# A change to a kernel

A Trainium2 kernel in Tile. Each change is traced through the code before it is run; then its result is given, and at the end why.

## The inputs

From the reference program:

~~~python
D_MODEL = 1024
BATCH = 1
SEQ = 1024
DEPTH = 1
GLA_HEADS = 4
GLA_HEAD_K = 64
GLA_HEAD_V = 128
GLA_DK = GLA_HEADS * GLA_HEAD_K
GLA_DV = GLA_HEADS * GLA_HEAD_V
GLA_GATE_RANK = 16
GLA_GATE_TAU = 16.0
GLA_CHUNK = 64
GLA_NORM_EPS = 1e-5
RWKV_HEADS = 8
RWKV_HEAD = 64
RWKV_DIM = RWKV_HEADS * RWKV_HEAD
RWKV_DECAY_RANK = 64
RWKV_ICLR_RANK = 64
RWKV_GATE_RANK = 128
RWKV_GN_EPS = 64e-5
ATT_HEADS = 8
ATT_HEAD = 64
ATT_DIM = ATT_HEADS * ATT_HEAD
DILATED_PATTERNS = ((128, 1), (512, 4), (2048, 16))
ATT_BLOCK = 128
N_BRANCH = 3
FFN_HIDDEN = -(-8 * D_MODEL // (3 * 256)) * 256
LN_EPS = 1e-5
DEEPNORM_ALPHA = (2 * DEPTH) ** 0.25
DEEPNORM_BETA = (8 * DEPTH) ** -0.25
GLA_WIDTHS = (GLA_DK, GLA_DK, GLA_DV, GLA_GATE_RANK, GLA_DV)
RWKV_WIDTHS = (RWKV_DIM, RWKV_DIM, RWKV_DIM, RWKV_DECAY_RANK, RWKV_ICLR_RANK, RWKV_GATE_RANK)
ATT_WIDTHS = (ATT_DIM, ATT_DIM, ATT_DIM)
RWKV_IN = sum(RWKV_WIDTHS)
D_IN = sum(GROUP_WIDTHS)
_first_inputs = setup_inputs
~~~

The reference program's inputs, by name, type and shape:

~~~text
x: float32 [1, 1024, 1024]
c: float32 [1, 1024]
w_ada: float32 [1, 1024, 6144]
b_ada: float32 [1, 6144]
w_in: float32 [1, 1024, 7952]
gla_w_alpha: float32 [1, 16, 256]
gla_b_alpha: float32 [1, 256]
gla_norm_g: float32 [1, 128]
rwkv_mu: float32 [1, 1792]
rwkv_w0: float32 [1, 512]
rwkv_w_up: float32 [1, 64, 512]
rwkv_a0: float32 [1, 512]
rwkv_a_up: float32 [1, 64, 512]
rwkv_g_up: float32 [1, 128, 512]
rwkv_k_k: float32 [1, 512]
rwkv_k_a: float32 [1, 512]
rwkv_r_k: float32 [1, 8, 64]
rwkv_gn_g: float32 [1, 512]
rwkv_gn_b: float32 [1, 512]
w_branch: float32 [1, 3, 512, 1024]
w_out: float32 [1, 1024, 1024]
ln1_g: float32 [1, 1024]
ln1_b: float32 [1, 1024]
ffn_w1: float32 [1, 1024, 5632]
ffn_w2: float32 [1, 2816, 1024]
ln2_g: float32 [1, 1024]
ln2_b: float32 [1, 1024]
~~~

## The kernel

This version passes the check below. Parts that the changes do not touch are left out, as marked.

~~~python
import math
from contextlib import ExitStack, contextmanager
import concourse.bass as bass
import concourse.tile as tile
from concourse import mybir
from concourse._compat import with_exitstack
from concourse.masks import make_identity
F32 = mybir.dt.float32
F32R = mybir.dt.float32r
I32 = mybir.dt.int32
AF = mybir.ActivationFunctionType
OP = mybir.AluOpType
PSUM = bass.MemoryType.PSUM
DRAM = bass.MemoryType.DRAM
P = 128
D = 1024
T = 1024
KT = D // P
NTT = T // P
HF = 512
CH = 64
NCH = T // CH
HID = 2816
NHB = HID // P
ALPHA = 2.0 ** 0.25
KAPPA = math.exp(-0.5)
LN2 = math.log(2.0)
HI = 100000
PF = (24, 24, 24, 29)
PIECES = ((0, 2), (2, 2), (4, 2), (6, 2))
MIX = (16, 3, 16, 8)
GATES_R, GATES_G, GATES_A = (4, 4, 5, 6), (0, 1), (0, 0, 0, 1)
G_Q, G_K, G_V, G_A, G_G = 0, 256, 512, 1024, 1040
R_0 = 1552
A_Q, A_K, A_V = 3344, 3856, 4368
GATE = 4880
@with_exitstack
def trunk(ctx: ExitStack, tc: tile.TileContext, a: dict, out: bass.AP, scratch: dict):
    nc = tc.nc
    PE, V, S, G = nc.tensor, nc.vector, nc.scalar, nc.gpsimd
    mm = PE.matmul
# ... lines 42 to 49 left out
    const = ctx.enter_context(tc.tile_pool(name="const", bufs=1))
    wpool = ctx.enter_context(tc.tile_pool(name="wpool", bufs=2))
    ident = const.tile([P, P], F32, name="ident")
    make_identity(nc, ident)
    bones = const.tile([P, P], F32, name="bones")
# ... lines 55 to 57 left out
    cen = const.tile([P, P], F32, name="cen")
    V.scalar_tensor_tensor(cen, bones, -1.0 / 64, ident, op0=OP.mult, op1=OP.add)
    ones = const.tile([P, P], F32, name="ones")
    V.memset(ones, 1.0)
    cst = const.tile([P, 8], F32, name="cst")
# ... lines 63 to 65 left out
    am_mask = const.tile([P, P], F32, name="am_mask")
    for q in range(2):
        r = slice(64 * q, 64 * q + 64)
        G.affine_select(out=am_mask[r, CH:P], in_=ones[r, 0:CH], pattern=[[1, CH]], compare_op=OP.is_ge,
                        fill=0.0, base=0, channel_multiplier=-1)
        G.affine_select(out=am_mask[r, 0:CH], in_=ones[r, 0:CH], pattern=[[1, CH]], compare_op=OP.is_gt,
                        fill=0.0, base=0, channel_multiplier=-1)
    col_of = {}
    cv = const.tile([P, P], F32, name="cv")
    def col(name, i=0):
        return cv[:, col_of[name] + i:col_of[name] + i + 1]
    dv = const.tile([P, 64], F32, name="dv")
    DV = {"omu": 0, "hw0": 14, "ha0": 18, "hka": 22, "omka": 26, "hng": 30}
    def dcol(name, i=0):
        return dv[:, DV[name] + i:DV[name] + i + 1]
    sh1 = const.tile([P, 8], F32, name="sh1")
    sc1 = const.tile([P, 8], F32, name="sc1")
    u2s = const.tile([P, 8], F32, name="u2s")
    u2b = const.tile([P, 8], F32, name="u2b")
    bada = const.tile([P, 48], F32, name="bada")
    def split(raw, hi, lo_):
        S.activation(hi, raw, AF.Copy)
        V.tensor_tensor(lo_, raw, hi.bitcast(F32), OP.subtract)
    def wblock(src, nk, pool=wpool):
        raw = pool.tile([P, nk, P], F32, name="wraw", tag="wraw")
        nc.sync.dma_start(raw, src.rearrange("(k p) c -> p k c", p=P))
        wh = pool.tile([P, nk, P], F32R, name="wh", tag="wh")
        wl = pool.tile([P, nk, P], F32R, name="wl", tag="wl")
# ... lines 94 to 102 left out
    def follow(marks, key):
        with ExitStack() as order:
            if key in marks:
                order.enter_context(tc.issue_after(marks[key]))
            yield
    first = {}
    last, dense_ins = [], []
    def dense(ps, wh, wl, uh, ul, nk, halves=(0, 1)):
        with ExitStack() as order:
            if len(last) > 3:
                order.enter_context(tc.issue_after(last[-1]))
            for k in range(nk):
                for w, u in ((wh, uh), (wh, ul), (wl, uh)):
                    for h in halves:
                        i = mm(ps[:, h * HF:(h + 1) * HF], w[:, k, :], u[k][h],
                               start=(k == 0 and w is wh and u is uh), stop=(k == nk - 1 and w is wl))
                        dense_ins.append(i.ins)
        last.append(i.ins)
    uctx = ExitStack()
    upool = uctx.enter_context(tc.tile_pool(name="upool", bufs=1))
    uh = [[upool.tile([P, HF], F32R, name=f"uh{k}{h}") for h in range(2)] for k in range(KT)]
    ul = [[upool.tile([P, HF], F32R, name=f"ul{k}{h}") for h in range(2)] for k in range(KT)]
    def ada(pool, col0, n, bufs):
        acc = None
        for k in range(KT):
            wt = pool.tile([P, n], F32, name="wada", bufs=bufs)
            nc.sync.dma_start(wt, w_ada[k * P:(k + 1) * P, col0:col0 + n])
            new = pool.tile([P, n], F32, name="acc" if k < KT - 1 else "sum", bufs=2 if k < KT - 1 else 2)
            if acc is None:
                V.tensor_scalar(new, wt, csil[:, k:k + 1], None, op0=OP.mult)
            else:
                V.scalar_tensor_tensor(new, wt, csil[:, k:k + 1], acc, op0=OP.mult, op1=OP.add)
            acc = new
        return acc
    def bcast(src, off, n):
        return bass.AP(tensor=src.tensor, offset=src.offset + off, ap=[[0, P], [1, n]])
    def half(h):
        return slice(h * HF, (h + 1) * HF)
    mix_ctx = ExitStack()
    gpool = uctx.enter_context(tc.tile_pool(name="gpool", bufs=2))
    psd = mix_ctx.enter_context(tc.tile_pool(name="psd", bufs=2, space=PSUM))
    def proj(c0, pool=None, psum=None, up=HI):
        with tc.high_priority(offset=up):
            wh, wl = wblock(w_in[:, c0:c0 + P], KT, pool or wpool)
        with tc.high_priority(offset=-HI - 64 * len(last)):
            ps = (psum or psd).tile([P, T], F32, name="psd", tag="psd")
            dense(ps, wh, wl, uh, ul, KT)
        return ps
    def shifted(blk, dst, **kw):
        ps = proj(R_0 + blk * P, **kw)
        with tc.high_priority(offset=HI):
            S.activation(dst, ps, AF.Identity, scale=dcol("omu", blk))
            V.scalar_tensor_tensor(dst[:, 1:T], ps[:, 0:T - 1], col("rwkv_mu", blk), dst[:, 1:T],
                                   op0=OP.mult, op1=OP.add)
    csil = const.tile([P, 8], F32, name="csil")
    with tc.tile_pool(name="p0", bufs=1) as p0, tc.tile_pool(name="ps0", bufs=2, space=PSUM) as ps0, \
            tc.tile_pool(name="ps1", bufs=1, space=PSUM) as ps1:
        rows = p0.tile([P, P], F32, name="rows")
        crow = p0.tile([56, P], F32, name="crow")
        at = 0
# ... lines 163 to 175 left out
        def load(k0, n):
            wq = p0.tile([P, KT, 2, 256], F32, name="wq", bufs=3)[:, :, :, 0:n * P]
            for k in range(0, KT, 4):
                for i in range(2):
                    nc.sync.dma_start(wq[:, k:k + 4, i, :], w_ada[
                        k * P:(k + 4) * P, i * D + k0 * P:i * D + (k0 + n) * P].rearrange("(k p) c -> p k c", p=P))
            xq = p0.tile([P, NTT, 256], F32, name="xq", bufs=3)[:, :, 0:n * P]
            nc.sync.dma_start(xq, x[:, k0 * P:(k0 + n) * P].rearrange("(t p) c -> p t c", p=P))
            return wq, xq
        with tc.high_priority(offset=3 * HI):
            ahead = [load(*PIECES[0])]
            pt = ps0.tile([P, 56], F32, name="pt", tag="t")
            PE.transpose(pt, crow, ident[0:56, 0:56])
            cth = const.tile([P, 8], F32, name="cth")
# ... lines 190 to 197 left out
        def modulation(j):
            wq, acc = ahead[j][0], None
            n = PIECES[j][1]
            for k in range(KT):
                new = p0.tile([P, 2, 256], F32, name="acc", bufs=3)[:, :, 0:n * P]
# ... lines 203 to 210 left out
        def finish(j, acc):
            k0, n = PIECES[j]
            pc = ps0.tile([P, 2, 2], F32, name="pc", tag="t")
            for i in range(2):
                for k in range(n):
                    mm(pc[:, i, k:k + 1], acc[:, i, k * P:(k + 1) * P], ones[:, 0:1], start=True, stop=True)
            V.tensor_tensor(sh1[:, k0:k0 + n], pc[:, 0, 0:n], bada[:, k0:k0 + n], OP.add)
            i = V.scalar_tensor_tensor(sc1[:, k0:k0 + n], pc[:, 1, 0:n], 1.0, bada[:, k0 + 8:k0 + 8 + n],
                                       op0=OP.add, op1=OP.add)
            first.setdefault("m", i.ins)
        def modulate(j):
            k0, n = PIECES[j]
            for k in range(k0, k0 + n):
                for h in range(2):
                    px = ps0.tile([P, 4, P], F32, name="px", tag="t")
                    for t in range(4):
                        PE.transpose(px[:, t, :], ahead[j][1][:, 4 * h + t, (k - k0) * P:(k - k0 + 1) * P], ident)
                    u = p0.tile([P, HF], F32, name="u", bufs=3)
# ... lines 229 to 249 left out
        pt = ps0.tile([P, P], F32, name="pt", tag="t")
# ... lines 251 to 260 left out
        with tc.high_priority(offset=HI):
            k0 = gpool.tile([P, T], F32, name="k0", tag="gate")
            shifted(4, k0, pool=p0, psum=ps1, up=2 * HI)
    psm = mix_ctx.enter_context(tc.tile_pool(name="psm", bufs=1, space=PSUM, reuse_waits="tile"))
    psc = mix_ctx.enter_context(tc.tile_pool(name="psc", bufs=2, space=PSUM, reuse_waits="tile"))
    psy = mix_ctx.enter_context(tc.tile_pool(name="psy", bufs=1, space=PSUM, reuse_waits="tile"))
    mixc_ctx = ExitStack()
    mixc = mixc_ctx.enter_context(tc.tile_pool(name="mixc", bufs=1, reuse_waits="tile"))
    reset = mixc.tile([P, NCH, CH], F32, name="reset")
# ... lines 270 to 273 left out
    def gate(count):
        for _ in range(min(count, len(gates))):
            g = gates.pop(0)
            ps = proj(GATE + g * P)
            th = gpool.tile([P, T], F32, name="gate", tag="gate")
            S.activation(th, ps, AF.Tanh, scale=0.5)
            nc.scalar.dma_start(scratch["gate"][g * P:(g + 1) * P, :], th)
    def rwkv():
        with ExitStack() as rc:
            t4 = rc.enter_context(tc.tile_pool(name="rw4", bufs=6, reuse_waits="tile"))
            bkp = rc.enter_context(tc.tile_pool(name="rwb", bufs=1, reuse_waits="tile"))
            early = rc.enter_context(tc.tile_pool(name="rw0", bufs=1, reuse_waits="tile"))
            two = rc.enter_context(tc.tile_pool(name="rw2", bufs=1, reuse_waits="tile"))
            one = rc.enter_context(tc.tile_pool(name="rw1", bufs=1, reuse_waits="tile"))
            tmp = rc.enter_context(tc.tile_pool(name="rwt", bufs=1, reuse_waits="tile"))
            ups = early.tile([P, RWKV], F32, name="ups")
            nc.scalar.dma_start(ups[0:64], a["rwkv_w_up"].rearrange("o k n -> (o k) n"))
            nc.scalar.dma_start(ups[64:128], a["rwkv_a_up"].rearrange("o k n -> (o k) n"))
            gup = one.tile([P, RWKV], F32, name="gup")
            nc.scalar.dma_start(gup, a["rwkv_g_up"].rearrange("o k n -> (o k) n"))
            lo = early.tile([P, T], F32, name="lo")
            shifted(12, lo, up=2 * HI)
            S.activation(lo[0:64], lo[0:64], AF.Tanh)
            glo = one.tile([P, T], F32, name="glo")
# ... lines 298 to 302 left out
    RWKV = 512
    def prep(hp, two, bkp, t4, ups, lo):
        cs = slice(hp * P, (hp + 1) * P)
        def t4t(name):
            return t4.tile([P, T], F32, name=name, tag="t")
        def v3(t):
            return t.rearrange("p (c t) -> p c t", t=CH)
        sg = t4t("sg")
        for h in range(2):
            pw = psm.tile([P, HF], F32, name="pw", tag="m")
            mm(pw, ups[0:64, cs], lo[0:64, half(h)], start=True, stop=True)
            S.activation(sg[:, half(h)], pw, AF.Tanh, bias=dcol("hw0", hp), scale=0.5)
        G.tensor_scalar(sg, sg, 0.5, 0.5, op0=OP.mult, op1=OP.add)
        cum = t4t("cum")
        V.tensor_tensor_scan(cum, reset, sg, 0.0, op0=OP.mult, op1=OP.add)
        E = t4.tile([P, NCH, CH + 1], F32, name="E", tag="t")
        G.memset(E[:, :, 0:1], 1.0)
        S.activation(E[:, :, 1:CH + 1], v3(cum), AF.Exp, scale=-KAPPA)
        dcys = two.tile([P, NCH], F32, name="dcys", bufs=2)
        V.tensor_copy(dcys[:, :, None], E[:, :, CH:CH + 1])
        Ei = t4t("Ei")
        S.activation(Ei, cum, AF.Exp, scale=KAPPA)
# ... lines 325 to 330 left out
        S.activation(kk, k, AF.Square, scale=col("rwkv_k_k", hp))
        ri = t4t("ri")
        for h in range(2):
            pk = psm.tile([P, HF], F32, name="pk", tag="m")
            mm(pk, bones, kk[:, half(h)], start=True, stop=True)
            V.tensor_scalar(ri[:, half(h)], pk, 1e-24, None, op0=OP.max)
        S.activation(ri, ri, AF.Ln, scale=2.0 ** 17)
        S.activation(ri, ri, AF.Exp, scale=-0.5, bias=c_kk)
        V.scalar_tensor_tensor(kk, k, col("rwkv_k_k", hp), ri, op0=OP.mult, op1=OP.mult)
        AR = two.tile([P, NCH, 2, CH], F32, name="AR", bufs=2)
        V.scalar_tensor_tensor(AR[:, :, 0, :], v3(kk), -1.0, E[:, :, 0:CH], op0=OP.mult, op1=OP.mult)
        th = t4t("th")
        for h in range(2):
            pa = psm.tile([P, HF], F32, name="pa", tag="m")
# ... lines 345 to 349 left out
        BK = bkp.tile([P, NCH, 2, CH], F32, name="BK")
        V.scalar_tensor_tensor(th, th, 1.0, kk, op0=OP.add, op1=OP.mult)
# ... lines 352 to 360 left out
        bv = two.tile([P, T], F32, name="bv")
        for h in range(2):
            pb = psm.tile([P, HF], F32, name="pb", tag="m")
            mm(pb, bones, rk[:, half(h)], start=True, stop=True)
            V.tensor_tensor(bv[:, half(h)], pb, v[:, half(h)], OP.mult)
        gate(GATES_R[hp])
        back = 48 * (GATES_R[hp] - 3) - PF[hp]
        return AR, BK, bv, v, dcys, len(dense_ins) - back
    def core(hp, two, tmp, t4, gup, glo, AR, BK, bv, v, dcys, behind):
        cs = slice(hp * P, (hp + 1) * P)
        def among(n):
            return tc.issue_after(dense_ins[min(behind + n, len(dense_ins) - 1)])
        BKT = two.tile([P, NCH, P], F32, name="BKT")
        for g in range(4):
            pt = psc.tile([P, 4, P], F32, name="pt", tag="m")
            for j in range(4):
                PE.transpose(pt[:, j, :], BK[:, 4 * g + j].rearrange("p a b -> p (a b)"), ident)
            S.activation(BKT[:, 4 * g:4 * g + 4, :], pt, AF.Copy)
        UV = two.tile([P, NCH, P], F32, name="UV")
        for g in range(2):
            pt = psc.tile([P, 4, P], F32, name="pt", tag="m")
            for j in range(4):
                mm(pt[:, j, :], v[:, (4 * g + j) * P:(4 * g + j + 1) * P], cen, start=True, stop=True)
            S.activation(UV[64:128, 8 * g:8 * g + 8:2, :], pt[0:64], AF.Copy)
            V.tensor_copy(UV[64:128, 8 * g + 1:8 * g + 8:2, :], pt[64:128])
        AM = two.tile([P, 32, P], F32, name="AM")
        am4 = am_mask[:, None, :].to_broadcast([P, 4, P])
        for g in range(8):
            pm = psc.tile([P, 4, P], F32, name="pm", tag="m")
            for j in range(4):
                hd, c = divmod(4 * g + j, 16)
                hr = slice(64 * hd, 64 * hd + 64)
                mm(pm[:, j, :], BK[hr, c].rearrange("p a b -> p (a b)"), AR[hr, c].rearrange("p a b -> p (a b)"),
                   start=True, stop=True)
            V.tensor_tensor(AM[:, 4 * g:4 * g + 4, :], pm, am4, OP.mult)
        X = t4.tile([64, 32, 32], F32, name="X", tag="t")
        for q in range(2):
            b = slice(32 * q, 32 * q + 32)
            V.transpose(X[b], AM[b, :, b].rearrange("p n t -> p t n"))
        TI = t4.tile([64, 32, 32], F32, name="TI", tag="t")
        G.memset(TI, 0.0)
        G.memset(TI.rearrange("p i j -> p (i j)")[:, 0:1024:33], 1.0)
        tw = t4.tile([64, 32 * 32], F32, name="tw", tag="t")
        for s in range(31):
            ni, nj = 31 - s, s + 1
            t3 = tw[:, 0:ni * nj].rearrange("p (i j) -> p i j", j=nj)
            V.tensor_tensor(t3, X[:, s + 1:32, s:s + 1].to_broadcast([64, ni, nj]),
                            TI[:, s:s + 1, 0:nj].to_broadcast([64, ni, nj]), OP.mult)
            V.tensor_tensor(TI[:, s + 1:32, 0:nj], TI[:, s + 1:32, 0:nj], t3, OP.add)
        TN = t4.tile([32, 32, 32], F32, name="TN", tag="t")
        V.transpose(TN.rearrange("p n j -> p j n"), TI[0:32].rearrange("p i j -> p j i"))
        FS = t4.tile([64, 32, 32], F32, name="FS", tag="t")
        for g in range(2):
            pf = psc.tile([64, 16, 32], F32, name="pf", tag="m")
            for j in range(16):
                n = 16 * g + j
                with among(n // MIX[0]):
                    mm(pf[32:64, j, :], AM[0:32, n, 32:64], TN[:, n, :], start=True, stop=True,
                       tile_position=(0, 32))
            S.activation(FS[32:64, 16 * g:16 * g + 16, :], pf[32:64], AF.Copy)
        TT = AM[0:64, :, 0:64]
        for q in range(2):
            b = slice(32 * q, 32 * q + 32)
            V.transpose(TT[b, :, b].rearrange("p n t -> p t n"), TI[b])
        for g in range(4):
            pa = psc.tile([P, 4, CH], F32, name="pav", tag="m")
            for j in range(4):
                c = 4 * g + j
                for hd in range(2):
                    hr = slice(64 * hd, 64 * hd + 64)
                    with among(32 // MIX[0] + c // MIX[3]):
                        mm(pa[hr, j, :], AM[64:128, 16 * hd + c, 0:64], UV[64:128, c, hr], start=True, stop=True)
            S.activation(UV[0:64, 4 * g:4 * g + 4, 0:64], pa[0:64], AF.Copy)
            V.tensor_copy(UV[0:64, 4 * g:4 * g + 4, 64:128], pa[64:128])
        for g in range(2):
            pf = psc.tile([64, 16, 32], F32, name="pf", tag="m")
            for j in range(16):
                n = 16 * g + j
                with among(32 // MIX[0] + NCH // MIX[3] + MIX[1] + n // MIX[2]):
                    mm(pf[0:32, j, :], FS[32:64, n, :], TT[32:64, n, 32:64], start=True, stop=True,
                       tile_position=(32, 0))
            S.activation(TT[0:32, 16 * g:16 * g + 16, 32:64], pf[0:32], AF.Copy)
        states = [two.tile([P, P], F32, name=f"st{i}") for i in range(2)]
        for st in states:
            G.memset(st, 0.0)
        Sst = None
        for c in range(NCH):
            W = UV[0:64, c, :]
            if Sst is not None:
                W = tmp.tile([64, P], F32, name="W", bufs=2)
                pw = psc.tile([P, CH], F32, name="pw2", tag="m")
                for hd in range(2):
                    hr = slice(64 * hd, 64 * hd + 64)
                    mm(pw[hr], AR[hr, c, 0, :], Sst[hr, hr], start=True, stop=True)
                for hd in range(2):
                    hr = slice(64 * hd, 64 * hd + 64)
                    V.tensor_tensor(W[:, hr], pw[hr], UV[0:64, c, hr], OP.add)
            pu = psc.tile([P, CH], F32, name="pu", tag="m")
            for hd in range(2):
                hr = slice(64 * hd, 64 * hd + 64)
                mm(pu[hr], TT[:, 16 * hd + c, :], W[:, hr], start=True, stop=True)
            for hd in range(2):
                hr = slice(64 * hd, 64 * hd + 64)
                S.activation(UV[0:64, c, hr], pu[hr], AF.Copy)
            if c < NCH - 1:
                pst = psc.tile([P, CH], F32, name="pst", tag="m")
                for hd in range(2):
                    hr = slice(64 * hd, 64 * hd + 64)
                    mm(pst[hr], BKT[:, c, hr], UV[:, c, hr], start=True, stop=True)
                Snew = states[c % 2]
                if Sst is not None:
                    sd = tmp.tile([P, CH], F32, name="sd", bufs=2)
                for hd in range(2):
                    hr = slice(64 * hd, 64 * hd + 64)
                    dcy = dcys[hr, c:c + 1]
                    if Sst is None:
                        V.tensor_scalar(Snew[hr, hr], pst[hr], dcy, None, op0=OP.mult)
                    else:
                        G.tensor_scalar(sd[hr], Sst[hr, hr], dcy, 1.0, op0=OP.mult, op1=OP.mult)
                        V.scalar_tensor_tensor(Snew[hr, hr], pst[hr], dcy, sd[hr], op0=OP.mult, op1=OP.add)
            if c % 8 == 0:
                py = psy.tile([P, 8, CH], F32, name="py", tag="y")
            if Sst is not None:
                mm(py[:, c % 8, :], Sst, AR[:, c, 1, :], start=True, stop=False)
            for hd in range(2):
                hr = slice(64 * hd, 64 * hd + 64)
                mm(py[hr, c % 8, :], UV[:, c, hr], AM[:, 16 * hd + c, 64:128], start=Sst is None,
                   stop=True)
            if c < NCH - 1:
                Sst = Snew
            if c % 8 == 7:
                h = c // 8
                hs = half(h)
                yc = py.rearrange("p a b -> p (a b)")
                sq = tmp.tile([P, HF], F32, name="sq")
                S.activation(sq, yc, AF.Square, scale=0.125)
                pvr = psc.tile([P, HF], F32, name="pvr", tag="m")
                mm(pvr, bones, sq, start=True, stop=True)
                S.activation(sq, pvr, AF.Ln, bias=c_gneps)
                S.activation(sq, sq, AF.Exp, scale=-0.5)
                yn = tmp.tile([P, HF], F32, name="yn")
                V.tensor_tensor(yn, yc, sq, OP.mult)
                S.activation(yn, yn, AF.Identity, scale=col("rwkv_gn_g", hp), bias=col("rwkv_gn_b", hp))
                G.tensor_tensor(yn, yn, bv[:, hs], OP.add)
                pg = psc.tile([P, HF], F32, name="pg", tag="m")
                mm(pg, gup[:, cs], glo[:, hs], start=True, stop=True)
                V.tensor_tensor(yn, pg, yn, OP.mult)
                nc.scalar.dma_start(scratch["o_b"][cs, hs], yn)
    def gla(lr):
        with ExitStack() as rc:
            one = rc.enter_context(tc.tile_pool(name="gl1", bufs=1, reuse_waits="tile"))
            tmp = rc.enter_context(tc.tile_pool(name="glt", bufs=1, reuse_waits="tile"))
            late = rc.enter_context(tc.tile_pool(name="gll", bufs=1, reuse_waits="tile"))
            raw = one.tile([P, KT, 16], F32, name="garaw")
            nc.scalar.dma_start(raw, w_in[:, G_A:G_A + 16].rearrange("(k p) c -> p k c", p=P))
            ghl = one.tile([P, KT, P], F32R, name="ghl")
            V.memset(ghl.bitcast(F32), 0.0)
            S.activation(ghl[:, :, 0:16], raw, AF.Copy)
            V.tensor_tensor(ghl[:, :, 16:32], raw, ghl[:, :, 0:16].bitcast(F32), OP.subtract)
            gh = one.tile([P, KT, P], F32R, name="gh")
            V.memset(gh.bitcast(F32), 0.0)
            S.activation(gh[:, :, 0:16], raw, AF.Copy)
            pga = psd.tile([P, T], F32, name="pga", tag="psd")
            for k in range(KT):
                for w, u in ((ghl, uh), (gh, ul)):
                    for h in range(2):
                        mm(pga[:, half(h)], w[:, k, :], u[k][h], start=(k == 0 and w is ghl),
                           stop=(k == KT - 1 and w is gh))
            ga = one.tile([32, T], F32, name="ga")
            S.activation(ga, pga[0:32], AF.Copy)
            wa = one.tile([32, 256], F32, name="wa")
            for i in range(2):
                nc.scalar.dma_start(wa[16 * i:16 * i + 16], a["gla_w_alpha"].rearrange("o k n -> (o k) n"))
            def keys(gp):
                q = tmp.tile([P, T], F32, name="gq")
                ps = proj(G_Q + gp * P)
                S.activation(q, ps, AF.Copy)
                k = tmp.tile([P, T], F32, name="gk")
                ps = proj(G_K + gp * P)
                S.activation(k, ps, AF.Copy)
                zt = tmp.tile([P, T], F32, name="zt")
                az = tmp.tile([P, T], F32, name="az")
                for h in range(2):
                    pz = psm.tile([P, HF], F32, name="pz", tag="m")
# ... lines 545 to 552 left out
                E = tmp.tile([P, NCH, CH], F32, name="gE")
                S.activation(E, az3, AF.Exp, scale=1.0 / 16)
                S.activation(zt, az, AF.Exp, scale=-1.0 / 16)
                dec = tmp.tile([P, NCH], F32, name="dec", bufs=2)
                V.tensor_copy(dec[:, :, None], E[:, :, CH - 1:CH])
                q3 = q.rearrange("p (c t) -> p c t", t=CH)
                AQ = late.tile([P, 2, NCH, CH], F32, name="AQ", bufs=2)
# ... lines 560 to 568 left out
                for g in range(2):
                    pa = psm.tile([P, 8, CH], F32, name="pa", tag="m")
# ... lines 571 to 580 left out
                KD = late.tile([P, NCH, CH], F32, name="KD")
                for g in range(2):
                    pt = psm.tile([P, 4, P], F32, name="pt", tag="m")
# ... lines 584 to 596 left out
            def values(gp, jobs):
                VS = late.tile([P, 2, NCH, P], F32, name="VS")
                sgg = [None, None]
                for hd in range(2):
                    hr = slice(64 * hd, 64 * hd + 64)
                    ot = slice(64 - 64 * hd, 128 - 64 * hd)
                    vraw = tmp.tile([P, T], F32, name="gv")
# ... lines 604 to 606 left out
                    for g in range(2):
                        pt = psc.tile([P, 4, P], F32, name="pt", tag="m")
# ... lines 609 to 613 left out
                    gth = tmp.tile([P, T], F32, name="gth")
                    S.activation(gth, ps, AF.Tanh, scale=0.5)
                    sgg[hd] = late.tile([P, T], F32, name="sgg", bufs=2)
# ... lines 617 to 619 left out
            def states(dec, KD, VS):
                for c in range(NCH - 1):
                    pd = psc.tile([P, P], F32, name="pd", tag="m")
                    for hd in range(2):
                        hr = slice(64 * hd, 64 * hd + 64)
                        ot = slice(64 - 64 * hd, 128 - 64 * hd)
                        mm(pd[hr], KD[ot, c, :], VS[ot, hd, c, :], start=True, stop=True)
                    for hd in range(2):
                        hr = slice(64 * hd, 64 * hd + 64)
                        V.scalar_tensor_tensor(VS[hr, hd, c + 1, :], VS[hr, hd, c, :], dec[hr, c:c + 1], pd[hr],
                                               op0=OP.mult, op1=OP.add)
            def outputs(gp, AQ, VS, sgg):
                for hd in range(2):
                    for g in range(2):
                        po = psy.tile([P, 8, CH], F32, name="po", tag="y")
# ... lines 635 to 638 left out
                        sq = late.tile([P, HF], F32, name="gsq")
                        S.activation(sq, pof, AF.Square, scale=128.0 ** -0.5)
                        pv = psc.tile([P, HF], F32, name="pv", tag="m")
# ... lines 642 to 645 left out
                        oa = late.tile([P, HF], F32, name="oa", bufs=1)
# ... lines 647 to 663 left out
    def attention():
        with ExitStack() as rc:
            one = rc.enter_context(tc.tile_pool(name="at1", bufs=1, reuse_waits="tile"))
            tmp = rc.enter_context(tc.tile_pool(name="att", bufs=1, reuse_waits="tile"))
            heads = [(slice(64 * i, 64 * i + 64), slice(64 - 64 * i, 128 - 64 * i)) for i in range(2)]
            def operands(hp):
                Q2 = one.tile([P, 2, T], F32R, name="Q2", bufs=2)
# ... lines 671 to 675 left out
                K2 = one.tile([P, 2, T], F32R, name="K2", bufs=2)
                KL = one.tile([P, T], F32R, name="KL", bufs=2)
# ... lines 678 to 682 left out
                v = gpool.tile([P, T], F32, name="av", tag="gate")
                ps = proj(A_V + hp * P)
                S.activation(v, ps, AF.Copy)
                VT = one.tile([P, 8, P], F32, name="VT", bufs=2)
                for g in range(2):
                    pt = psm.tile([P, 4, P], F32, name="pt", tag="m")
# ... lines 689 to 693 left out
            di = tmp.tile([P, 8, P], I32, name="di", tag="sc", bufs=3)
            G.iota(di, pattern=[[-P, 8], [-1, P]], base=7 * P, channel_multiplier=1)
            dist = one.tile([P, T], F32, name="dist")
            V.tensor_copy(dist, di.rearrange("p a b -> p (a b)"))
            m = tmp.tile([P, 8, P], F32, name="m", tag="sc", bufs=3)
# ... lines 699 to 704 left out
            lct = one.tile([P, 8, P], F32, name="lc")
# ... lines 706 to 719 left out
            def biases(hp):
                tabs = []
                for hd in range(2):
                    tb = tmp.tile([P, T], F32, name=f"tb{hd}")
                    V.scalar_tensor_tensor(tb, dist, -(2.0 ** -(2 * hp + hd + 1)), lc, op0=OP.mult, op1=OP.add)
                    tabs.append(tb)
                return tabs
            def weights(hp, qi, hd):
# ... lines 728 to 732 left out
                sc = tmp.tile([P, T], F32, name="sc", bufs=3)
                mx = tmp.tile([P, 5], F32, name="mx", bufs=4)
                parts = [(0, min(n, HF))] + ([(HF, n)] if n > HF else [])
                for pi, (k0, k1) in enumerate(parts):
                    pss = psc.tile([P, HF], F32, name="pss", tag="m")
# ... lines 738 to 747 left out
            def flip(qi, hd, sc, PT):
                for i, k0 in enumerate(range(0, qi + 1, 4)):
                    nk = min(4, qi + 1 - k0)
                    pt = psm.tile([P, 4, P], F32, name="pt", tag="m")
                    for j in range(nk):
                        PE.transpose(pt[:, j, :], sc[:, (k0 + j) * P:(k0 + j + 1) * P], ident)
                    dst = PT[:, k0:k0 + nk, (qi % 2) * P:(qi % 2 + 1) * P]
                    if (i + hd) % 2:
                        V.tensor_copy(dst, pt[:, 0:nk, :])
                    else:
                        S.activation(dst, pt[:, 0:nk, :], AF.Copy)
            def mix(hp, g, PTs):
                VT = ops[hp][3]
                po = psy.tile([P, 2 * P], F32, name="po", tag="y")
                nk = 2 * g + 2
                for kj in range(nk):
                    q0 = P if kj == nk - 1 else 0
                    for hd, (hr, _) in enumerate(heads):
                        mm(po[hr, q0:2 * P], VT[:, kj, hr], PTs[hd][:, kj, q0:2 * P], start=(kj == 0),
                           stop=(kj == nk - 1))
                oc = tmp.tile([P, 2 * P], F32, name="oc", bufs=2)
                V.tensor_copy(oc, po)
                nc.scalar.dma_start(scratch["o_c"][hp * P:(hp + 1) * P, 2 * P * g:2 * P * (g + 1)], oc)
# ... lines 771 to 773 left out
            for i in range(len(items) + 2):
# ... lines 775 to 783 left out
                if i >= 2:
                    hp, g, qi, hd = items[i - 2]
                    if (g, hd) not in PTs:
                        PTs[g, hd] = tmp.tile([P, 6 + 2 * (g % 2), 2 * P], F32, name=f"PT{hd}{g % 2}")
# ... lines 788 to 790 left out
    def late_rows(lr, h):
        cs = slice(4 * h, 4 * h + 4)
        def row(i, dst, acc):
            br = lr.tile([P, HF], F32, name="br", bufs=1)
            nc.gpsimd.dma_start(br, bcast(a["b_ada"], i * D + h * HF, HF))
            pr = psy.tile([P, HF], F32, name="pr", tag="y")
            with tc.issue_after(dense_ins[-1]):
                mm(pr, ones, acc, start=True, stop=True)
            V.scalar_tensor_tensor(br, pr, 1.0, br, op0=OP.add, op1=OP.add)
            nc.gpsimd.dma_start(scratch["rows"][dst:dst + 1, half(h)], br[0:1])
        def columns(i, dst, acc):
            pc = psy.tile([P, 4], F32, name="pc", tag="y")
# ... lines 803 to 806 left out
            if i == 3:
                t = lr.tile([P, 4], F32, name="u2t")
# ... lines 809 to 823 left out
    with tc.high_priority(offset=HI):
        rwkv()
        with tc.tile_pool(name="lr", bufs=2, side="right", reuse_waits="tile") as lr:
# ... lines 827 to 830 left out
    par = [uctx.enter_context(tc.tile_pool(name="par0", bufs=1, reuse_waits="tile"))]
    par_ctx = ExitStack()
    par.append(par_ctx.enter_context(tc.tile_pool(name="par1", bufs=1, reuse_waits="tile")))
    parts = [[[[pool.tile([P, HF], F32R, name=f"o{m}{k}{h}") for h in range(2)] for m in "hl"] for k in range(4)]
             for pool in par]
    with tc.tile_pool(name="mrg", bufs=1, reuse_waits="tile") as mrg:
        order_n = (1, 0, 2)
        def operand(i, k):
            for h in range(2):
                o = par[1].tile([P, HF], F32, name="ord", bufs=4)
                nc.scalar.dma_start(o, scratch[("o_a", "o_b", "o_c")[order_n[i]]][k * P:(k + 1) * P, half(h)])
                split(o, *(m[h] for m in parts[i % 2][k]))
# ... lines 843 to 845 left out
        for i, n in enumerate(order_n):
            for d in range(KT):
                wh, wl = wblock(w_br[n * 512:(n + 1) * 512, d * P:(d + 1) * P], 4)
                th = gpool.tile([P, T], F32, name="gate", tag="gate")
                nc.scalar.dma_start(th, scratch["gate"][n * D + d * P:n * D + (d + 1) * P, :])
                pj = psd.tile([P, T], F32, name="pj", tag="psd")
                dense(pj, wh, wl, [o[0] for o in parts[i % 2]], [o[1] for o in parts[i % 2]], 4)
                if i == 0:
                    acc[d] = mrg.tile([P, T], F32, name=f"macc{d}")
# ... lines 855 to 865 left out
        def out_weights(k, parts, pool=wpool):
            raw = pool.tile([P, D], F32, name="woraw", tag="wraw")
            nc.sync.dma_start(raw, w_out[k * P:(k + 1) * P, :])
            for h in range(2):
                split(raw[:, half(h)], *(m[h] for m in parts))
            return parts
# ... lines 872 to 878 left out
    def load_row(pool, src, off, name):
        t = pool.tile([P, D], F32, name=name, bufs=1)
        nc.scalar.dma_start(t, bcast(src, off, D))
        return t
    def norm_scale(pool, st):
        mv = pool.tile([P, 4], F32, name="mv", bufs=2)
        V.bn_aggr(mv[:, 0:2], st)
        S.activation(mv[:, 2:3], mv[:, 1:2], AF.Sqrt, bias=c_eps)
        V.reciprocal(mv[:, 2:3], mv[:, 2:3])
        V.scalar_tensor_tensor(mv[:, 3:4], mv[:, 0:1], -1.0, mv[:, 2:3], op0=OP.mult, op1=OP.mult)
        return mv
    pso = ctx.enter_context(tc.tile_pool(name="pso", bufs=1, space=PSUM, reuse_waits="tile"))
    with tc.tile_pool(name="wo", bufs=2, reuse_waits="tile") as wo:
        for k in range(4, KT):
            ws.append(out_weights(k, [[wo.tile([P, HF], F32R, name=f"wo{m}{k}{h}", bufs=1) for h in range(2)]
                                      for m in "hl"]))
        g1row = load_row(wo, scratch["rows"][0:1, :], 0, "g1row")
        for t in range(NTT):
            h2, o2 = divmod(t, 4)
            tl = slice(o2 * P, (o2 + 1) * P)
            pts = [pso.tile([P, 4, P], F32, name="ptn", tag="t", bufs=2) for _ in range(2)]
            acc = pso.tile([P, D], F32, name="woa", tag=f"o{t % 3}")
# ... lines 901 to 906 left out
            t1 = gpool.tile([P, D], F32, name="t1", tag="gate")
            st = wo.tile([P, 2, 6], F32, name="st", bufs=2)
            for h in range(2):
                xt = par[1].tile([P, HF], F32, name="xt", tag="ord", bufs=4)
# ... lines 911 to 917 left out
            for g, pt in enumerate(pts):
# ... lines 919 to 921 left out
                ut = par[1].tile([P, 4, P], F32, name="ut", tag="ord", bufs=4)
# ... lines 923 to 928 left out
    f2a = ctx.enter_context(tc.tile_pool(name="f2a", bufs=4, side="right", reuse_waits="tile"))
    with tc.tile_pool(name="f1", bufs=2, reuse_waits="tile") as f1:
        blocks = {}
        def block(j):
            i, part = divmod(j, 2)
            c0 = part * HID + i * P
            return pso.tile([P, T], F32, name="pgu", tag=f"o{(j + 2) % 3}"), *wblock(w1[:, c0:c0 + P], KT)
# ... lines 936 to 938 left out
        for j in range(2 * NHB):
# ... lines 940 to 944 left out
            if j % 2:
                i = j // 2
                sg = f1.tile([P, T], F32, name="sg")
                S.activation(sg, blocks.pop(j - 1)[0], AF.Silu)
                ht = f1.tile([P, T], F32, name="ht")
# ... lines 950 to 952 left out
    with tc.tile_pool(name="f2", bufs=2, reuse_waits="tile") as f2, \
            tc.tile_pool(name="f2l", bufs=4, reuse_waits="tile") as f2l:
        LATE = (4, 6)
# ... lines 956 to 958 left out
        V.tensor_scalar(ag, ag, ALPHA, None, op0=OP.mult)
        V.tensor_scalar(ab, ab, ALPHA, None, op0=OP.mult)
        for grp in range(2):
            hs = half(grp)
            acc = []
            for t in range(4):
                if t < 3:
                    both = pso.tile([P, T], F32, name="accf", tag=f"o{(t + 1) % 3}")
                    acc.append([both[:, half(h)] for h in range(2)])
                else:
                    acc.append([pso.tile([P, HF], F32, name="accf", tag="t", bufs=2) for _ in range(2)])
            def operands(k, pool):
                raw = f2a.tile([P, D], F32, name="w2raw", bufs=2)
                nc.sync.dma_start(raw, w2[k * P:(k + 1) * P, :])
                wh = pool.tile([P, D], F32R, name="w2h")
                wl = pool.tile([P, D], F32R, name="w2l")
                split(raw, wh, wl)
                raw = f2a.tile([P, HF], F32, name="hraw", bufs=2)
                nc.scalar.dma_start(raw, scratch["h"][k * P:(k + 1) * P, hs])
                hh = pool.tile([P, HF], F32R, name="hh")
                hl = pool.tile([P, HF], F32R, name="hl")
                split(raw, hh, hl)
                return wh, wl, hh, hl
            def step(k, t, ops, halves=(0, 1)):
                wh, wl, hh, hl = ops
                for m_, w_ in ((hh, wh), (hh, wl), (hl, wh)):
                    for h in halves:
                        mm(acc[t][h], m_[:, t * P:(t + 1) * P], w_[:, half(h)],
                           start=(k == 0 and m_ is hh and w_ is wh), stop=(k == NHB - 1 and m_ is hl))
            x1s = []
            for t in range(4):
                x1 = f2.tile([P, D], F32, name="x1r", bufs=4)
# ... lines 991 to 1000 left out
            for t in range(4):
# ... lines 1002 to 1006 left out
                t1 = f2.tile([P, D], F32, name="t1f", bufs=4)
                st = f2.tile([P, 2, 6], F32, name="st", bufs=2)
# ... lines 1009 to 1013 left out
                for h in range(2):
                    S.activation(t1[:, half(h)], t1[:, half(h)], AF.Identity, scale=mv[:, 2:3], bias=mv[:, 3:4])
                    E = V if t == 3 and grp == 1 else G
# ... lines 1017 to 1019 left out
_INS = ["x", "c", "w_ada", "b_ada", "w_in", "gla_w_alpha", "gla_b_alpha", "gla_norm_g", "rwkv_mu", "rwkv_w0",
        "rwkv_w_up", "rwkv_a0", "rwkv_a_up", "rwkv_g_up", "rwkv_k_k", "rwkv_k_a", "rwkv_r_k", "rwkv_gn_g",
        "rwkv_gn_b", "w_branch", "w_out", "ln1_g", "ln1_b", "ffn_w1", "ffn_w2", "ln2_g", "ln2_b"]
_SCRATCH = {"o_a": (512, T), "o_b": (512, T), "o_c": (512, T), "n1": (T, D), "h": (HID, T), "rows": (2, D),
            "gate": (3 * D, T)}
def kernel(**inputs):
# ... lines 1026 to 1030 left out
    for name in _INS:
        arr = _np.ascontiguousarray(inputs[name])
        arrays[f"in_{name}_dram"] = arr
        args[name] = nc.dram_tensor(f"in_{name}_dram", arr.shape, mybir.dt.from_np(arr.dtype),
                                    kind="ExternalInput").ap()
    out = nc.dram_tensor("out_0_dram", (1, T, D), F32, kind="ExternalOutput").ap()
    with tile.TileContext(nc) as tc, tc.tile_pool(name="scratch", bufs=1, space=DRAM) as dram:
        scratch = {n: dram.tile(list(s), F32, name="s_" + n) for n, s in _SCRATCH.items()}
# ... lines 1039 to 1042 left out
~~~

## The check

Each version is built for the chip and then run in the instruction-level simulator with its race detector on. The run must end, and the outputs must be finite and agree with the reference within bounds. A version can fail by a data race, a semaphore race, a deadlock, NaN or inf, wrong values, a read of memory that it has not written, or a refusal by the build. The simulator fills memory that was never written with NaN and refuses most reads of bytes that still belong to an earlier tile. Tile gives a tile its slot at its first write; tiles of one tag take their slots in the order in which the code first writes them, while other ready work may be reordered; a deadlock over slots is found when the kernel is built. The race detector takes semaphore waits and drains, with what follows from them, as order. Queue order serves between TensorE's matmuls and transposes, except in the row-tile case below; on another engine it does not order a compute instruction's write after an earlier compute instruction's read, whatever the distance. It also counts as data races, when nothing orders them, two engines on one PSUM bank and 32-partition quadrant, reads included; two matmuls from different row tiles of one tiling mode into one bank and quadrant; and two Pool instructions in which different Q7 cores both read or both write the same 16 partitions, the cores being counted from each operand's start partition. A wait on an engine's compute instruction covers its earlier compute instructions. Most reads of SBUF or PSUM bytes last written under another tensor's name are refused, padding included.

## Change 1, to the kernel above

~~~diff
--- before.py
+++ after.py
@@ -383,20 +383,19 @@
                 mm(pt[:, j, :], v[:, (4 * g + j) * P:(4 * g + j + 1) * P], cen, start=True, stop=True)
             S.activation(UV[64:128, 8 * g:8 * g + 8:2, :], pt[0:64], AF.Copy)
             V.tensor_copy(UV[64:128, 8 * g + 1:8 * g + 8:2, :], pt[64:128])
-        AM = two.tile([P, 32, P], F32, name="AM")
-        am4 = am_mask[:, None, :].to_broadcast([P, 4, P])
+        AM = two.tile([P, 2, 32, CH], F32, name="AM")
+        am4 = am_mask.rearrange("p (a t) -> p a t", a=2)[:, :, None, :].to_broadcast([P, 2, 4, CH])
         for g in range(8):
-            pm = psc.tile([P, 4, P], F32, name="pm", tag="m")
+            pm = psc.tile([P, 2, 4, CH], F32, name="pm", tag="m")
             for j in range(4):
-                hd, c = divmod(4 * g + j, 16)
+                c, hd = divmod(4 * g + j, 2)
                 hr = slice(64 * hd, 64 * hd + 64)
-                mm(pm[:, j, :], BK[hr, c].rearrange("p a b -> p (a b)"), AR[hr, c].rearrange("p a b -> p (a b)"),
-                   start=True, stop=True)
-            V.tensor_tensor(AM[:, 4 * g:4 * g + 4, :], pm, am4, OP.mult)
+                mm(pm[:, :, j], BK[hr, c].rearrange("p a b -> p (a b)"), AR[hr, c], start=True, stop=True)
+            V.tensor_tensor(AM[:, :, 4 * g:4 * g + 4], pm, am4, OP.mult)
         X = t4.tile([64, 32, 32], F32, name="X", tag="t")
         for q in range(2):
             b = slice(32 * q, 32 * q + 32)
-            V.transpose(X[b], AM[b, :, b].rearrange("p n t -> p t n"))
+            V.transpose(X[b], AM[b, 0, :, b].rearrange("p n t -> p t n"))
         TI = t4.tile([64, 32, 32], F32, name="TI", tag="t")
         G.memset(TI, 0.0)
         G.memset(TI.rearrange("p i j -> p (i j)")[:, 0:1024:33], 1.0)
@@ -415,10 +414,10 @@
             for j in range(16):
                 n = 16 * g + j
                 with among(n // MIX[0]):
-                    mm(pf[32:64, j, :], AM[0:32, n, 32:64], TN[:, n, :], start=True, stop=True,
+                    mm(pf[32:64, j, :], AM[0:32, 0, n, 32:64], TN[:, n, :], start=True, stop=True,
                        tile_position=(0, 32))
             S.activation(FS[32:64, 16 * g:16 * g + 16, :], pf[32:64], AF.Copy)
-        TT = AM[0:64, :, 0:64]
+        TT = AM[0:64, 0]
         for q in range(2):
             b = slice(32 * q, 32 * q + 32)
             V.transpose(TT[b, :, b].rearrange("p n t -> p t n"), TI[b])
@@ -429,7 +428,7 @@
                 for hd in range(2):
                     hr = slice(64 * hd, 64 * hd + 64)
                     with among(32 // MIX[0] + c // MIX[3]):
-                        mm(pa[hr, j, :], AM[64:128, 16 * hd + c, 0:64], UV[64:128, c, hr], start=True, stop=True)
+                        mm(pa[hr, j, :], AM[64:128, 0, 2 * c + hd], UV[64:128, c, hr], start=True, stop=True)
             S.activation(UV[0:64, 4 * g:4 * g + 4, 0:64], pa[0:64], AF.Copy)
             V.tensor_copy(UV[0:64, 4 * g:4 * g + 4, 64:128], pa[64:128])
         for g in range(2):
@@ -443,63 +442,61 @@
         states = [two.tile([P, P], F32, name=f"st{i}") for i in range(2)]
         for st in states:
             G.memset(st, 0.0)
+        Ws = [two.tile([P, P], F32, name=f"W{i}") for i in range(2)]
+        for W in Ws:
+            G.memset(W[64:128], 0.0)
         Sst = None
         for c in range(NCH):
-            W = UV[0:64, c, :]
-            if Sst is not None:
-                W = tmp.tile([64, P], F32, name="W", bufs=2)
-                pw = psc.tile([P, CH], F32, name="pw2", tag="m")
-                for hd in range(2):
-                    hr = slice(64 * hd, 64 * hd + 64)
-                    mm(pw[hr], AR[hr, c, 0, :], Sst[hr, hr], start=True, stop=True)
-                for hd in range(2):
-                    hr = slice(64 * hd, 64 * hd + 64)
-                    V.tensor_tensor(W[:, hr], pw[hr], UV[0:64, c, hr], OP.add)
-            pu = psc.tile([P, CH], F32, name="pu", tag="m")
+            W = Ws[c % 2]
+            if Sst is None:
+                V.tensor_copy(W[0:64], UV[0:64, c])
+            else:
+                pw = psc.tile([P, P], F32, name="pw2", tag="m")
+                mm(pw, AR[:, c].rearrange("p a b -> p (a b)"), Sst, start=True, stop=True)
+                V.tensor_tensor(W[0:64], pw[0:64], UV[0:64, c], OP.add)
+            pu = psc.tile([P, P], F32, name="pu", tag="m")
+            mm(pu, AM[:, 0, 2 * c:2 * c + 2].rearrange("p h t -> p (h t)"), W, start=True, stop=True)
             for hd in range(2):
                 hr = slice(64 * hd, 64 * hd + 64)
-                mm(pu[hr], TT[:, 16 * hd + c, :], W[:, hr], start=True, stop=True)
-            for hd in range(2):
-                hr = slice(64 * hd, 64 * hd + 64)
-                S.activation(UV[0:64, c, hr], pu[hr], AF.Copy)
+                S.activation(UV[0:64, c, hr], pu[hr, hr], AF.Copy)
             if c < NCH - 1:
-                pst = psc.tile([P, CH], F32, name="pst", tag="m")
-                for hd in range(2):
-                    hr = slice(64 * hd, 64 * hd + 64)
-                    mm(pst[hr], BKT[:, c, hr], UV[:, c, hr], start=True, stop=True)
+                pst = psc.tile([P, P], F32, name="pst", tag="m")
+                mm(pst, BKT[:, c], UV[:, c], start=True, stop=True)
                 Snew = states[c % 2]
                 if Sst is not None:
-                    sd = tmp.tile([P, CH], F32, name="sd", bufs=2)
+                    sd = tmp.tile([P, P], F32, name="sd", bufs=2)
+                    G.tensor_scalar(sd, Sst, dcys[:, c:c + 1], 1.0, op0=OP.mult, op1=OP.mult)
                 for hd in range(2):
                     hr = slice(64 * hd, 64 * hd + 64)
                     dcy = dcys[hr, c:c + 1]
                     if Sst is None:
-                        V.tensor_scalar(Snew[hr, hr], pst[hr], dcy, None, op0=OP.mult)
+                        V.tensor_scalar(Snew[hr, hr], pst[hr, hr], dcy, None, op0=OP.mult)
                     else:
-                        G.tensor_scalar(sd[hr], Sst[hr, hr], dcy, 1.0, op0=OP.mult, op1=OP.mult)
-                        V.scalar_tensor_tensor(Snew[hr, hr], pst[hr], dcy, sd[hr], op0=OP.mult, op1=OP.add)
-            if c % 8 == 0:
-                py = psy.tile([P, 8, CH], F32, name="py", tag="y")
+                        V.scalar_tensor_tensor(Snew[hr, hr], pst[hr, hr], dcy, sd[hr, hr], op0=OP.mult, op1=OP.add)
+            if c % 4 == 0:
+                py = psy.tile([P, 4, 2, CH], F32, name="py", tag="y")
             if Sst is not None:
-                mm(py[:, c % 8, :], Sst, AR[:, c, 1, :], start=True, stop=False)
-            for hd in range(2):
-                hr = slice(64 * hd, 64 * hd + 64)
-                mm(py[hr, c % 8, :], UV[:, c, hr], AM[:, 16 * hd + c, 64:128], start=Sst is None,
-                   stop=True)
+                mm(py[:, c % 4], Sst, AR[:, c, 1:2, :].to_broadcast([P, 2, CH]), start=True, stop=False)
+            mm(py[:, c % 4], UV[:, c], AM[:, 1, 2 * c:2 * c + 2], start=Sst is None, stop=True)
             if c < NCH - 1:
                 Sst = Snew
+            if c % 8 == 3:
+                yc = tmp.tile([P, 8, CH], F32, name="yc")
+            if c % 4 == 3:
+                for hd in range(2):
+                    hr = slice(64 * hd, 64 * hd + 64)
+                    S.activation(yc[hr, c % 8 - 3:c % 8 + 1], py[hr, :, hd], AF.Copy)
             if c % 8 == 7:
                 h = c // 8
                 hs = half(h)
-                yc = py.rearrange("p a b -> p (a b)")
+                yn = yc.rearrange("p a b -> p (a b)")
                 sq = tmp.tile([P, HF], F32, name="sq")
-                S.activation(sq, yc, AF.Square, scale=0.125)
+                S.activation(sq, yn, AF.Square, scale=0.125)
                 pvr = psc.tile([P, HF], F32, name="pvr", tag="m")
                 mm(pvr, bones, sq, start=True, stop=True)
                 S.activation(sq, pvr, AF.Ln, bias=c_gneps)
                 S.activation(sq, sq, AF.Exp, scale=-0.5)
-                yn = tmp.tile([P, HF], F32, name="yn")
-                V.tensor_tensor(yn, yc, sq, OP.mult)
+                V.tensor_tensor(yn, yn, sq, OP.mult)
                 S.activation(yn, yn, AF.Identity, scale=col("rwkv_gn_g", hp), bias=col("rwkv_gn_b", hp))
                 G.tensor_tensor(yn, yn, bv[:, hs], OP.add)
                 pg = psc.tile([P, HF], F32, name="pg", tag="m")
~~~

### Trace

1. Hunks in order.
- AM block: `AM` becomes [P,2,32,64], the same 16 KiB per partition. `pm` becomes [P,2,4,64] on psc tag "m", one bank. The index changes from n = 16·hd + c to n = 2c + hd (`c, hd = divmod(4 * g + j, 2)`). The matmul output `pm[:, :, j]` is strided.
- X transpose, `pf` matmul, `TT`, `pa` matmul: reindexed into `AM[..., 0, ...]`.
- Chunk loop: new `Ws` (2 × [P,P] in pool `two`, rows 64:128 zeroed on GpSimd). `pw`, `pu`, `pst` become single [P,P] matmuls, and `sd` becomes [P,P].
- Output: `py` becomes [P,4,2,64] every 4 chunks on psy tag "y". New SBUF tile `yc` [P,8,64] replaces the tile `yn`.

2. The `pm` loop in the passing code. `hd, c = divmod(4 * g + j, 16)`: g=0 gives n=0..3, all hd=0; g=3 gives n=12..15, hd=0; g=4 gives n=16..19, hd=1; g=7 gives hd=1. Each `pm` tile receives matmuls whose operands `BK[hr, c]` and `AR[hr, c]` all start at the same partition, 0 or 64. One row tile writes each PSUM tile.

3. The `pm` loop after the change. g=0: j=0 gives (c=0, hd=0), j=1 gives (0,1), j=2 gives (1,0), j=3 gives (1,1). g=4: (8,0), (8,1), (9,0), (9,1). g=7: (14,0), (14,1), (15,0), (15,1).
- The operands are `BK[hr, c]` [64,128] and `AR[hr, c]` [64,2,64], so K=64 and M=128.
- For hd=0 they start at partition 0, for hd=1 at partition 64. The Trainium skill, "TensorE: Matmul & The Clock Gate", states that the row position of a tile comes from the start partition of `lhsT`/`rhs`. So j=0 uses row tile 0 and j=1 uses row tile 64, both in one 64×128 tiling mode.
- The output `pm[:, :, j]` covers partitions 0..127, all four quadrants. `pm` holds 2·4·64·4 = 2048 B, one bank. j=0 writes bytes 0..255 and 1024..1279; j=1 writes bytes 256..511 and 1280..1535 of that bank.

4. Does anything order j=0 against j=1? Both are TensorE instructions writing disjoint columns of one tile, with no reader between them. `V.tensor_tensor(AM[:, :, 4 * g:4 * g + 4], pm, am4, OP.mult)` comes only after j=3. No `among`, wait or drain stands in the loop.
- Tile gives two TensorE instructions queue order only, and the check says queue order does not serve across row tiles.
- The Trainium skill, "PSUM — Partial Sum Buffer", states that different row tiles may not access one bank at once, and that two such writes into one bank and quadrant raise a collision.
- The check lists exactly this pair as a data race. It arises at hp=0, g=0, between j=0 and j=1, on every schedule.

5. Does a line removed by the change show that such pairs were tolerated? The old `mm(pw[hr], AR[hr, c, 0, :], Sst[hr, hr], ...)` used two row tiles into one bank, but its outputs `pw[0:64]` and `pw[64:128]` lie in quadrants 0–1 and 2–3. That pair shares no quadrant. The new `pm` pair shares all four, so the old line does not close step 4.

6. Could the build stop earlier?
- PSUM space: `pw`, `pu`, `pst` are 512 B each, padded to one bank as before. `py` is 4·2·64·4 = 2048 B, the same as the old 8·64·4. The bank count is unchanged.
- SBUF space per partition: `Ws` adds 1024 B. `W` (2 × 512 B) is removed. `sd` grows from 2×256 to 2×512 B. `yc` (2048 B) replaces `yn` (2048 B). Net growth is about 512 B, and the total cannot be formed from the printed lines.
- Operands: `am4` is partition plus three free dims with one step-0 dim, an SBUF input beside one PSUM input. `AM[:, 0, 2 * c:2 * c + 2]` merges to 128 contiguous elements. `AR[:, c, 1:2, :].to_broadcast([P, 2, CH])` is a step-0 moving operand; the Trainium skill does not say whether the build accepts it. The strided output stays in one bank. GpSimd touches only SBUF (`W[64:128]`, `sd`, `Sst`).
- No printed line forces a refusal.

7. Indices of `AM`. `pm[:, a, j, t]` = Σ BK·AR[c, a, t], multiplied by `am_mask[p, a·64+t]`, which matches the old columns. X, TI, TN, FS and TT treat n uniformly, so the new order passes through them. `pa` reads `AM[64:128, 0, 2 * c + hd]`: c=15, hd=1 gives n=31, in range. All of `AM` is written over g=0..7 before these reads.

8. `pw`, `W`, `pu`.
- `pw[0:64]` = AR[:,c,0]ᵀ·Sst. `Sst` is block-diagonal because the states are zeroed and only `[hr, hr]` is written. Column block hd therefore picks head hd, as the old per-head matmuls did.
- `W[0:64]` is written each trip, by a copy at c=0 and by an add afterwards. `W[64:128]` holds zeros from the memset.
- `pu` row (h,t) = Σ over rows 0:64 of TT[k, 2c+h, t]·W[k,:], plus rows 64:128 of `AM` times zero. Those rows are finite, so they add nothing. `pu[hr, hr]` equals the old `pu[hr]`.
- All three matmuls use K=128, a single row tile.

9. `pst` and `sd`. The diagonal blocks of BKT[:,c]ᵀ·UV[:,c] equal the old per-head products. `sd` reads the whole `Sst`, every byte of which was written by the memset under its own name. Both operands start at partition 0, so each Q7 core keeps its own 16 partitions. `Snew[hr, hr]`, `pst[hr, hr]` and `sd[hr, hr]` start in the same quadrant.

10. `py` accumulation. At c=0 one matmul runs with start=True. At c=1 the `Sst` matmul with start=True clears the bank's bits and sets columns 128..255; the `UV` matmul then accumulates on them. Slot 0 keeps its data. c=15 does the same in slot 3. `py[hr, :, hd]` holds the head's state term plus its intra-chunk term.

11. `yc`. At c=3 the tile is created and slots 0:4 are written on both halves; c=7 writes 4:8. c=11 takes a new tile with 0:4, and c=15 writes 4:8. It is fully written before Square at c=7 and c=15. With one `py` slot, the copy at c=3 frees it for c=4, and that copy depends on no later work. `yc` at c=11 waits only on the store from c=7. No slot cycle forms.

12. Weighing. The arithmetic of steps 7–11 agrees with the old code. A build refusal over the broadcast operand or over space is possible but not shown by any printed line. The fault of steps 3–5 is certain: matmuls from row tiles 0 and 64 write the same bank and quadrants of `pm` with only queue order between them. It is met at the first `pm` tile of the first head pair. The forecast is a data race, a PSUM bank conflict between row tiles.

Verdict before the run: it fails with a data race (chance of passing: 7 in 100).

### Result

The version failed with a data race.

~~~text
PsumBankConflict: PSUM bank conflict (core 0): PE WRITE(pm_1111) and the earlier PE WRITE(pm_1111) both use PSUM bank 5, partitions 0-31, and nothing orders them: the earlier instruction is PE instruction #373 and engine PE is only synchronized with PE instructions through #367. PSUM collision: two Tensor Engine matmuls from different row tiles (stationary operands at SBUF partitions 0 and 64, tiling mode 64x128) write the same PSUM bank quadrant (partitions 0-127 and 0-127) without ordering. The PE array runs different row tiles of one tiling mode concurrently; on trn2 this is NRT error 1004 (PSUM_COLLISION) at 4 or more fp32 columns per matmul and silently wrong sums at 1-2 columns.
Prior Instruction I-1112 :  PE Matmult wait:S[DVE_49]>=106 out=[dt.float32@pm_1111_set:[[512, 128], [256, 2], [1, 64]]] in=[dt.float32@AR_696_set:[[2048, 64], [1, 128]], dt.float32@BK_708_set:[[2048, 64], [1, 128]]] start_tensor_calc=True stop_tensor_calc=True tile_size=(64, 128) tile_position=(0, 0) 
Current Instruction I-1113 :  PE Matmult out=[dt.float32@pm_1111_set+64:[[512, 128], [256, 2], [1, 64]]] in=[dt.float32@AR_696_set+131072:[[2048, 64], [1, 128]], dt.float32@BK_708_set+131072:[[2048, 64], [1, 128]]] start_tensor_calc=True stop_tensor_calc=True tile_size=(64, 128) tile_position=(64, 0) 
~~~

## Trying a fix

Steps 3 and 4 found this: PE instructions I-1112 and I-1113 are j=0 and j=1 of `pm_1111`, row tiles 0 and 64, bank 5. Each `pm` needs one head. The half-height `G.memset(W[64:128], 0.0)` is made full height too.

~~~diff
--- before.py
+++ after.py
@@ -389,8 +389,9 @@
             pm = psc.tile([P, 2, 4, CH], F32, name="pm", tag="m")
             for j in range(4):
-                c, hd = divmod(4 * g + j, 2)
+                hd, c = divmod(4 * g + j, 16)
                 hr = slice(64 * hd, 64 * hd + 64)
                 mm(pm[:, :, j], BK[hr, c].rearrange("p a b -> p (a b)"), AR[hr, c], start=True, stop=True)
-            V.tensor_tensor(AM[:, :, 4 * g:4 * g + 4], pm, am4, OP.mult)
+            n0 = 8 * (g % 4)
+            V.tensor_tensor(AM[:, :, n0 + g // 4:n0 + 8:2], pm, am4, OP.mult)
         X = t4.tile([64, 32, 32], F32, name="X", tag="t")
         for q in range(2):
@@ -445,5 +446,5 @@
         Ws = [two.tile([P, P], F32, name=f"W{i}") for i in range(2)]
         for W in Ws:
-            G.memset(W[64:128], 0.0)
+            G.memset(W, 0.0)
         Sst = None
         for c in range(NCH):
~~~

Groups 0 to 3 now use only row tile 0 and groups 4 to 7 only row tile 64; the step-2 store fills even, then odd, indices 2c + hd, all 32. The full memset keeps Pool cores 4 to 7 on partitions 64 to 127, as in the `st` memsets; otherwise cores 0 to 3 would write them. No space is added. An unseen race or value fault later in the chunk loop remains the risk, judged modest. Chance of passing: 85 in 100.

The patched version passed the check.

The pass confirms the one-head `pm` tiles, which cure the fault; on a chip the patched version was not run. Given up is only the alternation of heads within a tile. "Each `pm` needs one head" is too strong, since a wait would also serve. The check's rule on Pool pairs goes by the 16 partitions that different Q7 cores write and needs no byte in common, but it counts a pair only when nothing orders it. The failing run stopped at `pm`, and the patched version holds both hunks, so the pass does not show that the memset hunk was needed.

## Why change 1 failed

The deciding rule stands in the message and in the Trainium skill, "PSUM — Partial Sum Buffer": different row tiles of one tiling mode must not write one bank and quadrant at once, and queue order does not separate them. In the passing kernel `divmod(4 * g + j, 16)` kept one head per `pm` tile. A chip would be harmed too (not run): each matmul writes 128 fp32 columns, and the skill page gives error 1004 from 4 columns up.

The trace in hindsight. Steps 3 and 4 decided it, and both hold. No step weighed the Q7 cores of `G.memset(W[64:128], 0.0)` against those of the `st` memsets. Step 6 could not form the SBUF total because allocations stand in left-out lines, and it left the step-0 moving operand `AR[:, c, 1:2, :].to_broadcast([P, 2, CH])` open. The build accepted both, since the run reached the race detector. The patched version differs only in the `pm` loop and in the height of the `W` memset, so the pass bears out the arithmetic of steps 7 to 11 in the simulator; on a chip it is not run.

To carry over. When a change reorders matmuls whose operands start at different partitions (0, 32, 64 or 96), list per PSUM tile which row tiles write it. Two row tiles of one tiling mode must not write one bank and quadrant without a wait or an explicit drain between them.
